# Input projection, seven-product section: weight half-sums moved from GpSimd to VectorE, with ScalarE order adjusted

A Trainium2 kernel in raw Bass, reviewed for correctness before it was run.

## The reference

~~~python
import jax, jax.numpy as jnp
from jax import lax
import numpy as np
D_MODEL = 1024
BATCH = 1
SEQ = 1024
DEPTH = 1
DEC_BATCH = 8
DEC_SEQ = 16
PAST_LEN = 512
CHUNK = 64
RMS_EPS = 1e-6
L2_EPS = 1e-6
A_HEADS = 8
A_HEAD_DIM = 64
A_WIDTH = A_HEADS * A_HEAD_DIM
A_PREV_CHUNKS = 8
A_REACH = A_PREV_CHUNKS * CHUNK
A_BAND = A_REACH + CHUNK
MAX_REL = 128
B_HEADS = 4
B_DK = 128
B_DV = 128
B_KW = B_HEADS * B_DK
B_VW = B_HEADS * B_DV
B_CONV_CH = 2 * B_KW + B_VW
CONV_WIDTH = 4
D_FF = 4 * D_MODEL
IN_SPLIT_SIZES = (A_WIDTH, A_WIDTH, A_WIDTH, B_CONV_CH, B_VW, B_HEADS, B_HEADS, D_MODEL, D_MODEL)
IN_COLS = sum(IN_SPLIT_SIZES)
kernel_name = "hybrid_chunkband_attn_gated_deltanet_step"
def _rms_norm(x, gain):
    xf = x.astype(jnp.float32)
    y = xf * lax.rsqrt(jnp.mean(jnp.square(xf), axis=-1, keepdims=True) + RMS_EPS)
    return (y * gain.astype(jnp.float32)).astype(x.dtype)
def _l2_normalize(x):
    xf = x.astype(jnp.float32)
    return xf * lax.rsqrt(jnp.sum(jnp.square(xf), axis=-1, keepdims=True) + L2_EPS)
def _rel_bias(rel_bias, rel):
    idx = jnp.clip(rel, -MAX_REL, MAX_REL) + MAX_REL
    return jnp.take(rel_bias.astype(jnp.float32), idx, axis=1)
def _band_attention_prompt(q, k, v, rel_bias):
    b, s, h, d = q.shape
    nc = s // CHUNK
    zeros = jnp.zeros((b, A_REACH, h, d), k.dtype)
    k_pad = jnp.concatenate([zeros, k], axis=1)
    v_pad = jnp.concatenate([zeros, v], axis=1)
    q_chunks = jnp.moveaxis(q.reshape(b, nc, CHUNK, h, d), 1, 0)
    t = jnp.arange(CHUNK)[:, None]
    m = jnp.arange(A_BAND)[None, :]
    bias = _rel_bias(rel_bias, t + A_REACH - m)
    scale = A_HEAD_DIM ** -0.5
    def one_chunk(args):
        c, qc = args
        start = c * CHUNK
        kb = lax.dynamic_slice_in_dim(k_pad, start, A_BAND, axis=1)
        vb = lax.dynamic_slice_in_dim(v_pad, start, A_BAND, axis=1)
        valid = jnp.arange(A_BAND) >= A_REACH - start
        sc = jnp.einsum('blhd,bmhd->bhlm', qc, kb, preferred_element_type=jnp.float32) * scale + bias
        sc = jnp.where(valid, sc, -jnp.inf)
        p = jax.nn.softmax(sc, axis=-1)
        return jnp.einsum('bhlm,bmhd->blhd', p.astype(vb.dtype), vb)
    out = lax.map(one_chunk, (jnp.arange(nc), q_chunks))
    return jnp.moveaxis(out, 0, 1).reshape(b, s, h, d)
def _band_attention_sample(q, k_all, v_all, rel_bias):
    t_len = q.shape[1]
    m_len = k_all.shape[1]
    past = m_len - t_len
    rel = jnp.arange(t_len)[:, None] + past - jnp.arange(m_len)[None, :]
    bias = _rel_bias(rel_bias, rel)
    sc = jnp.einsum('blhd,bmhd->bhlm', q, k_all, preferred_element_type=jnp.float32) * (A_HEAD_DIM ** -0.5) + bias
    p = jax.nn.softmax(sc, axis=-1)
    return jnp.einsum('bhlm,bmhd->blhd', p.astype(v_all.dtype), v_all)
def _causal_conv_silu(x_ext, conv_w):
    t_len = x_ext.shape[1] - (CONV_WIDTH - 1)
    y = x_ext[:, 0:t_len] * conv_w[0]
    for i in range(1, CONV_WIDTH):
        y = y + x_ext[:, i:i + t_len] * conv_w[i]
    return jax.nn.silu(y)
def _gated_delta_rule(q, k, v, g, beta, s0):
    f32 = jnp.float32
    b, t_len, h, dk = q.shape
    dv = v.shape[-1]
    L = CHUNK if t_len % CHUNK == 0 else t_len
    nc = t_len // L
    def chunks(x):
        x = x.astype(f32).reshape((b, nc, L, h) + x.shape[3:])
        return jnp.moveaxis(x, 3, 2)
    q = chunks(q) * (dk ** -0.5)
    k = chunks(k)
    v = chunks(v)
    g = chunks(g)
    beta = chunks(beta)
    gc = jnp.cumsum(g, axis=-1)
    tril = jnp.tril(jnp.ones((L, L), bool))
    strict = jnp.tril(jnp.ones((L, L), bool), -1)
    diff = gc[..., :, None] - gc[..., None, :]
    decay = jnp.where(tril, jnp.exp(jnp.where(tril, diff, 0.0)), 0.0)
    kk = jnp.einsum('bnhid,bnhjd->bnhij', k, k)
    a_mat = jnp.where(strict, beta[..., None] * kk * decay, 0.0) + jnp.eye(L, dtype=f32)
    rhs = jnp.concatenate([v * beta[..., None], k * (beta * jnp.exp(gc))[..., None]], axis=-1)
    sol = lax.linalg.triangular_solve(a_mat, rhs, left_side=True, lower=True, unit_diagonal=True)
    u = sol[..., :dv]
    w = sol[..., dv:]
    qk = jnp.einsum('bnhid,bnhjd->bnhij', q, k) * decay
    q_dec = q * jnp.exp(gc)[..., None]
    k_dec = k * jnp.exp(gc[..., -1:] - gc)[..., None]
    g_last = jnp.exp(gc[..., -1])
    def step(s, inp):
        u_c, w_c, qk_c, qd_c, kd_c, gl_c = inp
        v_new = u_c - jnp.einsum('bhld,bhde->bhle', w_c, s)
        o = jnp.einsum('bhld,bhde->bhle', qd_c, s) + jnp.einsum('bhij,bhje->bhie', qk_c, v_new)
        s = s * gl_c[..., None, None] + jnp.einsum('bhld,bhle->bhde', kd_c, v_new)
        return s, o
    xs = tuple(jnp.moveaxis(a, 1, 0) for a in (u, w, qk, q_dec, k_dec, g_last))
    s_fin, o = lax.scan(step, s0.astype(f32), xs)
    o = o.transpose(1, 0, 3, 2, 4).reshape(b, t_len, h, dv)
    return o, s_fin
def _layer(x, cache_k, cache_v, conv_buf, delta_s0,
           norm_mix_pre, w_in, rel_bias, conv_w, a_log, dt_bias, delta_norm_w,
           w_proj_a, w_proj_b, w_out, norm_mix_post, norm_mlp_pre, w_up, w_down, norm_mlp_post):
    b, t_len, _ = x.shape
    h = _rms_norm(x, norm_mix_pre)
    p = h @ w_in
    split_at = [int(i) for i in np.cumsum(IN_SPLIT_SIZES)[:-1]]
    qa, ka, va, qkv_b, z_b, a_b, b_b, gate_a, gate_b = jnp.split(p, split_at, axis=-1)
    qa = qa.reshape(b, t_len, A_HEADS, A_HEAD_DIM)
    ka = ka.reshape(b, t_len, A_HEADS, A_HEAD_DIM)
    va = va.reshape(b, t_len, A_HEADS, A_HEAD_DIM)
    if cache_k is None:
        oa = _band_attention_prompt(qa, ka, va, rel_bias)
        keep = min(A_REACH, t_len)
        new_k, new_v = ka[:, t_len - keep:], va[:, t_len - keep:]
    else:
        k_all = jnp.concatenate([cache_k.astype(ka.dtype), ka], axis=1)
        v_all = jnp.concatenate([cache_v.astype(va.dtype), va], axis=1)
        oa = _band_attention_sample(qa, k_all, v_all, rel_bias)
        new_k, new_v = ka, va
    x_ext = jnp.concatenate([conv_buf.astype(qkv_b.dtype), qkv_b], axis=1)
    new_conv = x_ext[:, -(CONV_WIDTH - 1):]
    c = _causal_conv_silu(x_ext, conv_w)
    qb, kb, vb = jnp.split(c, [B_KW, 2 * B_KW], axis=-1)
    qb = _l2_normalize(qb.reshape(b, t_len, B_HEADS, B_DK))
    kb = _l2_normalize(kb.reshape(b, t_len, B_HEADS, B_DK))
    vb = vb.reshape(b, t_len, B_HEADS, B_DV)
    g = -jnp.exp(a_log.astype(jnp.float32)) * jax.nn.softplus(a_b.astype(jnp.float32) + dt_bias.astype(jnp.float32))
    beta = jax.nn.sigmoid(b_b.astype(jnp.float32))
    ob, s_new = _gated_delta_rule(qb, kb, vb, g, beta, delta_s0)
    zb = z_b.reshape(b, t_len, B_HEADS, B_DV).astype(jnp.float32)
    ob = (_rms_norm(ob, delta_norm_w) * jax.nn.silu(zb)).astype(x.dtype).reshape(b, t_len, B_VW)
    y_a = oa.reshape(b, t_len, A_WIDTH) @ w_proj_a
    y_b = ob @ w_proj_b
    merged = jax.nn.sigmoid(gate_a) * y_a + jax.nn.sigmoid(gate_b) * y_b
    x = x + _rms_norm(merged @ w_out, norm_mix_post)
    h2 = _rms_norm(x, norm_mlp_pre)
    f = jnp.square(jax.nn.relu(h2 @ w_up)) @ w_down
    x = x + _rms_norm(f, norm_mlp_post)
    return x, new_k, new_v, new_conv, s_new.astype(x.dtype)
def setup_inputs(seed: int = 0) -> dict:
    key = jax.random.key(seed)
    ks = jax.random.split(key, 24)
    f32 = jnp.float32
    cache_len = min(A_REACH, PAST_LEN)
    def nrm(k, shape, scale):
        return jax.random.normal(k, shape, f32) * scale
    def gain(k, shape):
        return 1.0 + 0.02 * jax.random.normal(k, shape, f32)
    return {
        'x_prompt': nrm(ks[0], (BATCH, SEQ, D_MODEL), 1.0),
        'x_sample': nrm(ks[1], (DEC_BATCH, DEC_SEQ, D_MODEL), 1.0),
        'cache_attn_k': nrm(ks[2], (DEPTH, DEC_BATCH, cache_len, A_HEADS, A_HEAD_DIM), 1.0),
        'cache_attn_v': nrm(ks[3], (DEPTH, DEC_BATCH, cache_len, A_HEADS, A_HEAD_DIM), 1.0),
        'state_conv': nrm(ks[4], (DEPTH, DEC_BATCH, CONV_WIDTH - 1, B_CONV_CH), 1.0),
        'state_delta': nrm(ks[5], (DEPTH, DEC_BATCH, B_HEADS, B_DK, B_DV), B_DK ** -0.5),
        'norm_mix_pre': gain(ks[6], (DEPTH, D_MODEL)),
        'w_in': nrm(ks[7], (DEPTH, D_MODEL, IN_COLS), D_MODEL ** -0.5),
        'rel_bias': nrm(ks[8], (DEPTH, A_HEADS, 2 * MAX_REL + 1), 0.2),
        'conv_w': nrm(ks[9], (DEPTH, CONV_WIDTH, B_CONV_CH), CONV_WIDTH ** -0.5),
        'a_log': jnp.log(jax.random.uniform(ks[10], (DEPTH, B_HEADS), f32, 1.0, 16.0)),
        'dt_bias': nrm(ks[11], (DEPTH, B_HEADS), 0.1),
        'delta_norm_w': gain(ks[12], (DEPTH, B_DV)),
        'w_proj_a': nrm(ks[13], (DEPTH, A_WIDTH, D_MODEL), A_WIDTH ** -0.5),
        'w_proj_b': nrm(ks[14], (DEPTH, B_VW, D_MODEL), B_VW ** -0.5),
        'w_out': nrm(ks[15], (DEPTH, D_MODEL, D_MODEL), D_MODEL ** -0.5),
        'norm_mix_post': gain(ks[16], (DEPTH, D_MODEL)),
        'norm_mlp_pre': gain(ks[17], (DEPTH, D_MODEL)),
        'w_up': nrm(ks[18], (DEPTH, D_MODEL, D_FF), D_MODEL ** -0.5),
        'w_down': nrm(ks[19], (DEPTH, D_FF, D_MODEL), D_FF ** -0.5),
        'norm_mlp_post': gain(ks[20], (DEPTH, D_MODEL)),
    }
def reference(x_prompt, x_sample, cache_attn_k, cache_attn_v, state_conv, state_delta,
              norm_mix_pre, w_in, rel_bias, conv_w, a_log, dt_bias, delta_norm_w,
              w_proj_a, w_proj_b, w_out, norm_mix_post, norm_mlp_pre, w_up, w_down, norm_mlp_post):
    b = x_prompt.shape[0]
    yp, ys = x_prompt, x_sample
    pk, pv, pc, ps = [], [], [], []
    sk, sv, sc, ss = [], [], [], []
    for l in range(DEPTH):
        weights = (norm_mix_pre[l], w_in[l], rel_bias[l], conv_w[l], a_log[l], dt_bias[l], delta_norm_w[l],
                   w_proj_a[l], w_proj_b[l], w_out[l], norm_mix_post[l], norm_mlp_pre[l], w_up[l], w_down[l],
                   norm_mlp_post[l])
        conv0 = jnp.zeros((b, CONV_WIDTH - 1, B_CONV_CH), yp.dtype)
        s0 = jnp.zeros((b, B_HEADS, B_DK, B_DV), jnp.float32)
        yp, k1, v1, c1, s1 = _layer(yp, None, None, conv0, s0, *weights)
        ys, k2, v2, c2, s2 = _layer(ys, cache_attn_k[l], cache_attn_v[l], state_conv[l], state_delta[l], *weights)
        pk.append(k1); pv.append(v1); pc.append(c1); ps.append(s1)
        sk.append(k2); sv.append(v2); sc.append(c2); ss.append(s2)
    return (yp, ys, jnp.stack(pk), jnp.stack(pv), jnp.stack(pc), jnp.stack(ps),
            jnp.stack(sk), jnp.stack(sv), jnp.stack(sc), jnp.stack(ss))
_drawn_inputs = setup_inputs
def setup_inputs(seed=0):
    import zlib
    import numpy as np
    out = dict(_drawn_inputs(seed))
    spreads = {}
    factors = {'dt_bias': 3.915,
     'delta_norm_w': 37.28,
     'norm_mix_post': 10.265,
     'norm_mlp_pre': 37.399,
     'norm_mlp_post': 64.425,
     'rel_bias': 6.114,
     'cache_attn_k': 3.377}
    for name, (base, spread) in spreads.items():
        noise = np.random.default_rng([zlib.crc32(name.encode()), seed]).standard_normal(out[name].shape)
        drawn = base * np.exp(spread * noise) if base else spread * noise
        out[name] = __import__('jax').numpy.asarray(drawn.astype(out[name].dtype))
    for name, factor in factors.items():
        out[name] = (out[name] * factor).astype(out[name].dtype)
    return out
~~~

## The kernel before

This version passed the check below.

Parts that the change does not touch are left out, as marked.

~~~python
import math
from contextlib import ExitStack
import concourse.bass as bass
from concourse import mybir
ALU = mybir.AluOpType
ACT = mybir.ActivationFunctionType
AX = mybir.AxisListType
F32 = mybir.dt.float32
F32R = mybir.dt.float32r
P = 128
D = 1024
DC = D // P
TP = 1024
NB, TS = 8, 16
T = TP + NB * TS
NT = T // P
NPT = TP // P
TG, NTG = 384, T // 384
AH, AD = 8, 64
AW = AH * AD
REACH = 512
NR = 128
HB, DK = 4, 128
CW = 4
CONV = 3 * HB * DK
CC = CONV // P
FF = 4 * D
EPS = 1e-6
NEG = -1.0e30
COL_Z = 3 * AW + CONV
COL_AB = COL_Z + HB * DK
COL_GATE = COL_AB + 2 * HB
NSLAB = (COL_AB // P, 2 * D // P)
LEVELS = (1, 2, 4, 8, 16, 32)
WRING = 2
SLAB = 4 * DC * P
# ... lines 37 to 43 left out
def sems(env, tag, *names):
    made = [env.nc.alloc_semaphore(name=f"{tag}_{n}") for n in names]
# ... lines 46 to 51 left out
def weight_pipe(env, tag, memory):
    w = Env()
    w.raw, w.hi, w.lo = memory
    w.landed = sems(env, tag, *[f"w_landed{i}" for i in range(WRING)])
    w.hi_made, w.lo_made, w.prod = sems(env, tag, "w_hi_made", "w_lo_made", "prod")
    return w
def slab_memory(env, tag, c):
    return [[c.enter_context(env.nc.sbuf_tensor(f"{tag}_{kind}{i}", [P, DC, P], dt)) for i in range(WRING)]
            for kind, dt in (("w_raw", F32), ("w_hi", F32R), ("w_lo", F32R))]
def load_slab(sp, w, i, s, src):
    sp.wait_ge(w.lo_made, 2 * i + s + 1)
    sp.dma_start(w.raw[s][:, :, :], src).then_inc(w.landed[s], 16)
def split_hi(act, w, i, s, last=None):
    act.wait_ge(w.landed[s], 16 * i + 16)
    act.wait_ge(*(last or (w.prod, NTG * (2 * i + s + 1))))
    act.activation(w.hi[s][:, :, :], w.raw[s][:, :, :], ACT.Copy).then_inc(w.hi_made, 1)
# ... lines 68 to 82 left out
def stage_norm_in(env):
# ... lines 84 to 89 left out
    RING, HRING = 4, 6
    with ExitStack() as c:
        x = nc.alloc_sbuf_tensor_at("n_x", [P, NT, D], F32, offset=env.arena)
        junk = c.enter_context(nc.sbuf_tensor("n_junk", [P, D], F32))
        ss = c.enter_context(nc.sbuf_tensor("n_ss", [P, NT], F32))
        root = c.enter_context(nc.sbuf_tensor("n_root", [P, NT], F32))
        rstd = c.enter_context(nc.sbuf_tensor("n_rstd", [P, NT], F32))
        h = c.enter_context(nc.sbuf_tensor("n_h", [P, HRING, 4, P], F32))
        diag = c.enter_context(nc.sbuf_tensor("n_diag", [P, 2, P], F32))
        st = c.enter_context(nc.sbuf_tensor("n_state", [NB * (CW - 1), CONV], F32))
        own = [c.enter_context(nc.psum_tensor(f"n_ps{i}", [P, 512], F32)) for i in range(2)]
# ... lines 101 to 107 left out
        NV = 7
        w = env.w_in_pipe
        w_in = I["w_in"].rearrange("l (c p) n -> p (l c) n", p=P)
        AHEAD = 2
        SLAB_AT = (4, 5)
# ... lines 113 to 117 left out
        def gain(dve, g):
# ... lines 119 to 123 left out
            dve.tensor_tensor(h[:, g % HRING, :, :], ps[g % RING][:, :, :],
                              bc(env.gains[:, 0, 4 * half:4 * half + 4], 2, P), ALU.mult).then_inc(gained, 1)
        def split_low(eng, g):
            eng.wait_ge(hi_made, g + 1)
            eng.tensor_tensor(out_of(env.x_lo, g), h[:, g % HRING, :, :],
                              out_of(env.x_hi, g).bitcast(F32), ALU.subtract
                              ).then_inc(lo_odd if g % 2 else lo_even, 1)
        @block.sync
        def _(sp):
# ... lines 133 to 137 left out
            for t in range(1, NT):
                sp.dma_start(x[:, t, :], xp[t] if t < NPT else xs).then_inc(xl[t], 16)
                if t in SLAB_AT:
                    n = SLAB_AT.index(t)
                    sp.dma_start(w.raw[n][:, :, :], w_in[:, :, n * P:(n + 1) * P]).then_inc(w.landed[n], 16)
            sp.wait_ge(wab_clear, 1)
            sp.dma_start(env.wab[:, :, 0:2 * HB], w_in[:, :, COL_AB:COL_GATE]).then_inc(env.ab_land, 16)
# ... lines 145 to 155 left out
        def _(act):
            act.wait_ge(const, 1)
            for t in range(NT):
# ... lines 159 to 169 left out
                if t - 1 in SLAB_AT:
                    split_hi(act, w, 0, SLAB_AT.index(t - 1))
            for g in range(2 * (NT - AHEAD), 2 * NT):
                split(act, g)
# ... lines 174 to 198 left out
        def _(pool):
# ... lines 200 to 216 left out
            for t in range(NT):
                split_low(pool, 2 * t)
                if t + 1 in SLAB_AT:
                    split_lo(pool, w, 0, SLAB_AT.index(t + 1))
        @block.tensor
        def _(pe):
# ... lines 223 to 258 left out
def stage_in_proj(env):
    nc, I = env.nc, env.inp
    with ExitStack() as c:
# ... lines 262 to 266 left out
        ORDER = ([(i, "out") for i in (0, 1, 2)] + [(6, "conv"), (3, "out"), (7, "conv"), (4, "out"), (8, "conv"), (5, "out")]
                 + [x for n in (9, 10, 11) for x in ((n, "conv"), (n + 5, "out"))]
                 + [(i, "z") for i in (12, 13)] + [(i, "out") for i in range(17, sum(NSLAB) // 2)])
        KIND = [kind for _, kind in ORDER]
        def count(i, *kinds):
            return sum(kind in kinds for kind in KIND[:i])
        env.proj_sent = ([(sem, 16 * count(len(ORDER), "out")) for sem in sent]
                         + [(sem, 16 * count(len(ORDER), "conv", "z")) for sem in y_sent])
# ... lines 275 to 287 left out
        row_bank = c.enter_context(nc.psum_tensor("i_rows", [P, 512], F32))
# ... lines 289 to 291 left out
        pab_bank = c.enter_context(nc.psum_tensor("i_pab", [P, 512], F32))
# ... lines 293 to 295 left out
        NA, NZ = 3 * AW // P, COL_Z // P
        NS = sum(NSLAB)
        w_in = I["w_in"].rearrange("l (c p) n -> p (l c) n", p=P)
        HALF = NS // 2
        CREDIT = env.credit
        S0, S1 = 3, HALF - 1
        NM, NE = 9, 10
        SKIP = S1 - S0
        sprod, sev, usum, uhi_made, ulo_made, x_dve, x_act = sems(
            env, "i", "seven_products", "seven_read", "w_sums", "w_sums_hi", "w_sums_lo", "x_sums_dve", "x_sums_act")
        at = (nc.sbuf_base + 31) // 32 * 32
# ... lines 307 to 319 left out
        T_sum[4] = [nc.alloc_sbuf_tensor_at(f"i_t4_{kind}_sum", [P, DC, T], F32, offset=env.x_at + 4 * DC * T * n)[:, H0, G1]
                    for n, kind in enumerate(("hi", "lo"))]
        X = {1: x_part["11"], 2: x_part["21"], 3: x_part["22"], 4: T_[4], 5: T_[1], 6: T_[2], 7: T_[3]}
        TSUM = {3: (x_part["22"], x_part["12"], ALU.subtract), 1: (x_part["12"], x_part["11"], ALU.subtract),
                2: (T_[3], x_part["11"], ALU.add), 4: (T_[2], x_part["21"], ALU.subtract)}
        U, U_sum = {}, {}
        for k in (7, 5, 6, 3):
            (hi, _), (lo, U_sum[k]) = (low(f"i_u{k}_{kind}", [P, DC // 2, P]) for kind in ("hi", "lo"))
            U[k] = (hi, lo)
        w11, w12, w21, w22 = (w.raw[s_][:, h, :] for s_ in range(2) for h in (H0, H1))
        USUM = {7: (w11, w21, ALU.subtract), 5: (w21, w22, ALU.add), 6: (U_sum[5], w11, ALU.subtract),
                3: (w12, U_sum[6], ALU.subtract)}
        UORDER = (7, 5, 6, 3)
        PORDER = ("a", 1, 2, "b", 4, 6, 7, 5, 3)
# ... lines 334 to 336 left out
        RESTORE_AT = S1 - 3
        X_STEPS = ((1, 0, 0, ((3, 0),)), (1, 0, 1, ((3, 1),)), (1, 0, 2, ((3, 2),)), (1, 1, 0, ((1, 0),)),
# ... lines 339 to 342 left out
        X_TOTAL = {k: x_order.index((k, 2)) + 1 for k in TSUM}
        X_READY = {k: x_order.index((t, 3)) + 1 if t else 1 for k, t in ((4, 4), (5, 1), (6, 2), (7, 3), (3, None))}
        bank = {"a": row_bank, 1: pab_bank, 2: ps[0], "b": ps[1], 4: ps[2], 6: ps[3], 7: ps[4], 5: ps[5], 3: ps[1]}
        def cols(i, s):
            n = 2 * ORDER[i][0] + s
            first = n * P if n < NSLAB[0] else COL_GATE + (n - NSLAB[0]) * P
            return slice(first, first + P)
        def rows_of(i, s):
            n = 2 * ORDER[i][0] + s
            return slice(n * P, n * P + P)
        def seven(i, p):
            return sprod, NM * (i - S0) + p
        def read(i, e):
            return sev, NE * (i - S0) + e
        @block.sync
        def _(sp):
            for i in range(1, HALF):
                if i > S0:
                    sp.wait_ge(usum, 4 * (min(i, S1) - S0))
                for s in range(2):
                    load_slab(sp, w, i, s, w_in[:, :, cols(i, s)])
            qkv_end = 1 + max(i for i in range(HALF) if ORDER[i][0] < NA // 2)
            for s in range(2):
                sp.wait_ge(sent[s], 16 * count(qkv_end, "out"))
            sp.wait_ge(*seven(S1 - 1, NM))
            for dst, row, sem in ((env.v, 2 * AW, env.v_in), (env.k, AW, env.qk_in), (env.q, 0, env.qk_in)):
                sp.dma_start(dst[:, :, :], env.proj[row:row + AW, :].rearrange("(c p) t -> p c t", p=P)
                             ).then_inc(sem, 16)
        @block.gpsimd
        def _(pool):
            def w_sum(k):
                one, two, op = USUM[k]
                pool.tensor_tensor(U_sum[k], one, two, op).then_inc(usum, 1)
            def w_sum_lo(i, k):
                pool.wait_ge(uhi_made, 4 * (i - S0) + UORDER.index(k) + 1)
                pool.tensor_tensor(U[k][1], U_sum[k], U[k][0].bitcast(F32), ALU.subtract).then_inc(ulo_made, 1)
            for i in range(1, HALF):
                split_lo(pool, w, i, 0)
                if i != S0:
                    split_lo(pool, w, i, 1)
                if not S0 <= i < S1:
                    continue
                if i == S0:
                    pool.wait_ge(w.landed[1], 16 * i + 16)
                for e, k in enumerate(UORDER):
                    if i > S0:
                        pool.wait_ge(*seven(i - 1, PORDER.index(k) + 1))
                    if k in (6, 3):
                        pool.wait_ge(usum, 4 * (i - S0) + e)
                    w_sum(k)
                if i == S0:
                    split_lo(pool, w, i, 1)
                for k in UORDER:
                    w_sum_lo(i, k)
        @block.scalar
        def _(act):
            def slab_hi(i, s):
                if i <= S0:
                    split_hi(act, w, i, s)
                elif i <= S1:
                    split_hi(act, w, i, s, seven(i - 1, 2 * s + 3))
                else:
                    split_hi(act, w, i, s, (prod, NTG * (2 * (i - SKIP) + s + 1)))
            def x_sum_hi(k):
                act.wait_ge(x_dve, X_TOTAL[k])
                act.activation(T_[k][0], T_sum[k][1], ACT.Copy).then_inc(x_act, 1)
            def w_sum_hi(i, k):
                act.wait_ge(usum, 4 * (i - S0) + UORDER.index(k) + 1)
                act.activation(U[k][0], U_sum[k], ACT.Copy).then_inc(uhi_made, 1)
            def whole(i, s):
                if S0 <= i < S1:
                    act.wait_ge(*read(i, 10 - 2 * s))
                else:
                    at = i if i < S0 else i - SKIP
                    act.wait_ge(free, 3 * (2 * at + s) + 3 + CREDIT)
            def store(i, s):
                whole(i, s)
                act.dma_start(env.proj[rows_of(i, s), :], st[s][:, :]).then_inc(sent[s], 16)
            def silu(i, s):
                n = 2 * count(i, "conv", "z") + s
                if KIND[i] == "conv":
                    act.wait_ge(conv_c, n + 1)
                else:
# ... lines 426 to 428 left out
                act.dma_start(env.proj[rows_of(i, s), :], y[s][:, :]).then_inc(y_sent[s], 16)
            for s in range(2):
                split_hi(act, w, 1, s)
                store(0, s)
            act.wait_ge(tail, 2)
            act.activation(env.beta[:, :, :], env.ab[:, :, 1, :], ACT.Sigmoid).then_inc(gact, 1)
            act.activation(env.alog[:, :], env.alog[:, :], ACT.Exp).then_inc(gact, 1)
            act.wait_ge(gated, 3)
            act.activation(sp_e[:, :, :], sp_e[:, :, :], ACT.Exp, scale=-1.0).then_inc(gact, 1)
            act.wait_ge(gact, 3)
            act.activation(sp_e[:, :, :], sp_e[:, :, :], ACT.Ln, bias=1.0).then_inc(gact, 1)
            slab_hi(2, 0)
            store(1, 0)
            x_sum_hi(3)
            slab_hi(2, 1)
            store(1, 1)
            x_sum_hi(1)
            slab_hi(3, 0)
            store(2, 0)
            x_sum_hi(2)
            for k in UORDER:
                w_sum_hi(S0, k)
            slab_hi(3, 1)
            x_sum_hi(4)
            store(2, 1)
            for i in range(S0, S1):
                before = i > S0 and KIND[i - 1] != "out"
                slab_hi(i + 1, 0)
                if before:
                    silu(i - 1, 0)
                slab_hi(i + 1, 1)
                more = i + 1 < S1
                if more:
                    w_sum_hi(i + 1, 7)
                    w_sum_hi(i + 1, 5)
                if before:
                    silu(i - 1, 1)
                if KIND[i] == "out":
                    store(i, 1)
                if more:
                    w_sum_hi(i + 1, 6)
                if KIND[i] == "out":
                    store(i, 0)
                if more:
                    w_sum_hi(i + 1, 3)
                if i == RESTORE_AT + 1:
                    act.wait_ge(x_dve, len(x_order) + 3)
                    act.activation(R[0], R_sum[1], ACT.Copy).then_inc(x_act, 1)
            for i in range(S1, HALF):
                for s in range(2):
                    if i + 1 < HALF:
                        slab_hi(i + 1, s)
                    store(i, s)
            act.wait_ge(env.v_in, 16)
            act.wait_ge(env.qk_in, 32)
        @block.vector
        def _(dve):
            dve.sem_inc(free, CREDIT)
            for s in range(2):
                dve.memset(rp[s][:, 0:CW - 1], 0.0).then_inc(halo, 1)
            dve.tensor_reduce(strips[:, :], env.ident[:, :].rearrange("p (j c) -> p c j", j=4)[:, 0:2 * HB, :], AX.X, ALU.add
                              ).then_inc(ab_read, 1)
            def copied(i, s, g):
# ... lines 492 to 522 left out
            sums = 0
            def sum_step(one, two, op, out, out_sum, n, made):
                nonlocal sums
                if n < 2:
                    dve.wait_ge(x_dve, sums) if sums else None
                    dve.tensor_tensor(out_sum[n], one[n].bitcast(F32), two[n].bitcast(F32), op).then_inc(x_dve, 1)
                elif n == 2:
                    dve.wait_ge(x_dve, sums)
# ... lines 531 to 535 left out
            for i, s, g, todo in X_STEPS:
                copied(i, s, g)
                for k, n in todo:
                    sum_step(*TSUM[k], T_[k], T_sum[k], n, tuple(TSUM).index(k) + 1)
            def restore(n):
                if n == 0:
# ... lines 542 to 545 left out
            def part_of(i, s, g):
                if KIND[i] == "conv":
                    return rp[s][:, hist + g * TG:hist + (g + 1) * TG]
                return (st if KIND[i] == "out" else y)[s][:, g * TG:(g + 1) * TG]
            def y_free(i, s):
                k = count(i, "conv", "z")
                if k:
                    dve.wait_ge(y_sent[s], 16 * k)
            def last_group(i, s):
                dve.wait_ge(*seven(i, 3 * s + 1))
                src = bank["ab"[s]]
                if KIND[i] != "conv":
                    if KIND[i] == "out":
                        dve.wait_ge(sent[s], 16 * count(i, "out"))
                    else:
                        y_free(i, s)
                    dve.tensor_copy(part_of(i, s, 2), src[:, 0:TG]).then_inc(sev, 1)
                    return
                cc = 2 * count(i, "conv") + s
                rest = TP - 2 * TG
                if cc >= 2:
                    dve.wait_ge(conv_c, 2 * count(i, "conv"))
                dve.tensor_copy(rs[s][:, :, 0:hist], env.state_t[:, cc, :].rearrange("p (b w) -> p b w", w=hist)
                                ).then_inc(conv_in, 1)
                dve.tensor_copy(rp[s][:, hist + 2 * TG:hist + TP], src[:, 0:rest]).then_inc(conv_in, 1)
                dve.tensor_copy(rs[s][:, :, hist:], src[:, rest:TG].rearrange("p (b t) -> p b t", t=TS)
                                ).then_inc(sev, 1)
            def first_product(i):
                dve.wait_ge(*seven(i, 2))
                dve.tensor_copy(part_of(i, 0, 0), bank[1][:, 0:TG]).then_inc(sev, 1)
            def groups(i):
                def m(k):
                    return bank[k][:, 0:TG]
                c11, c12, c21, c22 = (part_of(i, s, g) for s in range(2) for g in range(2))
                dve.wait_ge(*seven(i, 6))
                dve.wait_ge(*read(i, 2))
                dve.tensor_tensor(c12, c11, m(6), ALU.add).then_inc(sev, 1)
                dve.wait_ge(*read(i, 4))
                dve.tensor_tensor(c11, c11, m(2), ALU.add).then_inc(sev, 1)
                dve.wait_ge(*seven(i, 7))
                dve.tensor_tensor(c21, c12, m(7), ALU.add).then_inc(sev, 1)
                dve.wait_ge(*seven(i, 8))
                dve.wait_ge(*read(i, 6))
                dve.tensor_tensor(c22, c21, m(5), ALU.add).then_inc(sev, 1)
                dve.wait_ge(*read(i, 7))
                dve.tensor_tensor(c21, c21, m(4), ALU.subtract).then_inc(sev, 1)
                dve.tensor_tensor(c12, c12, m(5), ALU.add).then_inc(sev, 1)
                dve.wait_ge(*seven(i, 9))
                dve.wait_ge(*read(i, 9))
                dve.tensor_tensor(c12, c12, m(3), ALU.add).then_inc(sev, 1)
            def convolved(i, s):
                n = 2 * count(i, "conv") + s
                dve.wait_ge(*read(i, NE))
                dve.wait_ge(conv_in, 2 * n + 2)
                dve.wait_ge(halo, 2)
                dve.tensor_copy(env.conv_tail[:, n, 0:hist], rp[s][:, TP:TP + hist]).then_inc(tail, 1)
                dve.tensor_copy(env.conv_tail[:, n, hist:].rearrange("p (b w) -> p b w", w=hist),
                                rs[s][:, :, TS:TS + hist]).then_inc(tail, 1)
                y_free(i, s)
                for j in range(CW):
                    for half in range(2):
                        if half == 0:
                            o, v = y[s][:, 0:TP], rp[s][:, j:j + TP]
                        else:
                            o = y[s][:, TP:].rearrange("p (b t) -> p b t", t=TS)
                            v = rs[s][:, :, j:j + TS]
                        wj = env.convw[:, j, n:n + 1]
                        if j == 0:
                            ins = dve.tensor_scalar(o, v, wj, None, ALU.mult)
                        else:
                            dve.wait_ge(conv_y, 6 * n + 2 * (j - 1) + half + 1)
                            ins = dve.scalar_tensor_tensor(out=o, in0=v, scalar=wj, in1=o,
                                                           op0=ALU.mult, op1=ALU.add)
                        if j < CW - 1:
                            ins.then_inc(conv_y, 1)
                        elif half == 1:
                            ins.then_inc(conv_c, 1)
            for i in range(S0, S1):
                before = i > S0 and KIND[i - 1] == "conv"
                if before:
                    convolved(i - 1, 0)
                last_group(i, 0)
                first_product(i)
                last_group(i, 1)
                if before:
                    convolved(i - 1, 1)
                groups(i)
# ... lines 633 to 635 left out
                if i == RESTORE_AT + 1:
                    restore(3)
            for i in range(S1, HALF):
                for s in range(2):
                    for g in range(NTG):
                        copied(i, s, g)
        @block.tensor
        def _(pe):
# ... lines 644 to 694 left out
            pe.wait_ge(tail, 2)
            for i in range(S0, S1):
                for s, mine in ((0, ((1, H0), (2, H1))), (1, ((4, H1),))):
                    pe.wait_ge(w.lo_made, 2 * i + s + 1 + WRING)
# ... lines 699 to 705 left out
                for k in (6, 7, 5, 3):
                    pe.wait_ge(ulo_made, 4 * (i - S0) + UORDER.index(k) + 1)
                    if i == S0 and k != 3:
                        pe.wait_ge(x_dve, X_READY[k])
                    bank_free(i, k)
                    block(U[k][0], U[k][1], X[k], bank[k])
            pe.wait_ge(*read(S1 - 1, NE))
            pe.wait_ge(x_dve, len(x_order) + 4)
            for i in range(S1, HALF):
                plain(i, i - SKIP)
def stage_attention(env):
    nc, I, O_ = env.nc, env.inp, env.out
    SC = AD ** -0.5
    KEYS = 5 * P
    STEP = AH + 1
    NU = NPT * STEP
    SR = 5
    HIST = CW - 1
    ROWS = (NB + 1) * HIST
# ... lines 725 to 735 left out
    with ExitStack() as c:
        def sb(name, shape):
            return c.enter_context(nc.sbuf_tensor("a_" + name, shape, F32))
# ... lines 739 to 744 left out
        FAR = KEYS - 2 * P
# ... lines 746 to 766 left out
        S = c.enter_context(nc.psum_tensor("a_S", [P, 1536], F32))
        TR = [c.enter_context(nc.psum_tensor(f"a_TR{i}", [P, 512], F32)) for i in range(2)]
        TT, TK, O = (c.enter_context(nc.psum_tensor(f"a_{name}", [P, 512], F32)) for name in ("TT", "TK", "O"))
        scratch = nc.dram_tensor("bias_ext", [AH, 3 * P], F32).ap()
        overlap = bass.AP(scratch.tensor, 0, [[1, P], [3 * P, AH], [1, 2 * P]])
        block = c.enter_context(nc.Block())
        PRE = ([("v", t) for t in range(NT)] + [("k", t) for t in range(NPT // 2, NT)]
               + [("tail", t) for t in range(CC // 4)] + [("bias", t) for t in range(AH // 2)])
        NPRE = len(PRE)
# ... lines 776 to 792 left out
        def first_col(h, n):
            return 0 if h % 2 == 0 else 1536 - n * P
        def scale(eng, u):
            x = s[u % SR][:, 0:keys_of(u)[2] * P if prompt(u) else KEYS]
            return eng.tensor_scalar(x, x, rinv[:, u % SR:u % SR + 1], None, ALU.mult)
        def values_at(st):
            b, h = divmod(st, STEP)
# ... lines 800 to 813 left out
        STEPS = NU + AH
        side = {}
        for st in range(STEPS):
            for kind, job in (("K", key_at(st)), ("X", result_at(st))):
                if job is not None:
                    side[kind, job] = len(side)
        @block.sync
# ... lines 821 to 863 left out
        def _(pool):
# ... lines 865 to 874 left out
            fresh(env.ones[:, :], 1.0)
            for k, L in enumerate((64, TS)):
                nb = P // L
                fresh(env.cum[:, k, :], 1.0)
# ... lines 879 to 890 left out
                sel(member, [[L, nb]], L - 1, -1)
            for k, s in enumerate(LEVELS):
                nb = P // (2 * s)
                fresh(env.level[:, k, :], 1.0)
# ... lines 895 to 913 left out
            pool.tensor_copy(bias_s[:, 0:FAR], bc(bias_s[:, FAR], 1, FAR)).then_inc(far_made, 1)
        def pre_read(eng, n, copy, sem):
            kind, t = PRE[n]
            eng.wait_ge(pre_made, n + 1)
            bank = banks[n % 4]
            if kind == "v":
# ... lines 920 to 928 left out
        def _(act):
# ... lines 930 to 947 left out
            for st in range(STEPS):
                if 0 <= st - 3 < NU:
                    turned(st - 3)
                if st < NU:
# ... lines 952 to 956 left out
                    act.activation(x, x, ACT.Exp, scale=-1.0, bias=nmax[:, st % SR:st % SR + 1],
                                   accum_out=rsum[:, st % SR:st % SR + 1]).then_inc(p_made, 1)
                if key_at(st) is not None:
                    key(key_at(st))
        @block.vector
        def _(dve):
# ... lines 963 to 1028 left out
            for st in range(STEPS):
                u = out_at(st)
                if u is not None:
                    out(u)
                if st < NU and (st % STEP % 2 == 0):
                    soft(st)
                if result_at(st) is not None:
                    stood(result_at(st))
                if st < NU and st % STEP % 2 == 0 and prompt(st):
                    soft(st + 1)
                if st + 1 < NU and not prompt(st + 1):
                    b = (st + 1) // STEP
                    if n_qd == 2:
# ... lines 1042 to 1052 left out
        def _(pe):
            for n, (kind, t) in enumerate(PRE):
                if n >= 4:
                    pe.wait_ge(pre_a if n % 2 == 0 else pre_d, (n - 4) // 2 + 1)
# ... lines 1057 to 1075 left out
            def scores_pair(u):
# ... lines 1077 to 1079 left out
                W = n * P
# ... lines 1081 to 1153 left out
            for st in range(STEPS):
                if st < NU:
                    if not prompt(st):
                        scores_stream(st)
                    elif st % STEP % 2 == 0:
                        scores_pair(st)
                if 0 <= st - 3 < NU:
                    turn(st - 3)
                if key_at(st) is not None:
                    turn_keys(key_at(st))
                if result_at(st) is not None:
                    turn_stream(result_at(st))
                u = values_at(st)
                if u is not None:
                    if prompt(u):
                        values_pair(u)
                    else:
                        values_stream(u)
def stage_delta(env):
    nc, I, O_ = env.nc, env.inp, env.out
    L = 64
    NC = NT * 2
    SAMPLE = 2
    GROUPS = [range(a, min(a + 4, NC)) for a in range(0, NC, 4)]
    NG = len(GROUPS)
# ... lines 1179 to 1185 left out
    STEPS = ["pair", "turn", "x0", "x0t"] + [f"{j}{x}" for j in range(1, len(LEVELS)) for x in "ab"] + ["solve"]
    def scan_places(g):
        out = {}
        ns = [n for n in GROUPS[g] if n >= SAMPLE]
        at = 0 if len(ns) == 4 or g + 1 == NG else 2
        for i, n in enumerate(ns):
            out.setdefault(STEPS[at + 2 * i], []).append(("scan", n, "read"))
            out.setdefault(STEPS[at + 2 * i + 1], []).append(("scan", n, "write"))
# ... lines 1194 to 1219 left out
    def schedule():
        out = [("grp", 0, "decay"), ("grp", 0, "sums"), ("grp", 0, "cols")]
        for g, mine in enumerate(GROUPS):
            more = between(g)
            for s in STEPS:
                out += [("prep", n, s) for n in mine if s in steps(n) and not (n == 1 and s == "solve")]
                out += more[s]
        last = GROUPS[-1]
# ... lines 1228 to 1230 left out
    SCHED = schedule()
    def has(eng, item):
        kind, n, s = item
        if kind == "grp":
            return {"decay": ("pool", "pe", "act"), "sums": ("pool" if n else "act", "pe", "dve"), "cols": ("pe", "act", "dve")}[s].count(eng)
        if kind == "prep":
            return {"pair": ("pe", "dve", "pool"), "turn": ("pe", "act", "dve", "pool"), "x0": ("pe", "dve"),
                    "x0t": ("pe", "act", "pool"), "solve": ("pe", "act")}.get(
                        s, ("pe", "act") if s.endswith("a") else ("pe", "dve")).count(eng)
        if kind == "scan":
            return {"read": ("pe", "dve", "act", "pool"), "write": ("pe", "dve"), "out": ("pe", "dve", "act")}[s].count(eng)
        if kind == "heads":
            return {"mask": ("pool",), "read": ("pe", "dve", "act", "pool"), "out": ("pe", "dve", "act"),
                    "spread": ("dve",), "write": ("pe", "dve")}[s].count(eng)
        return {"mean": ("dve", "act"), "norm": ("dve",)}.get(s, ("pe", "dve")).count(eng)
    place = {}
    for eng in ("pe", "act", "dve", "pool"):
        for kind in ("grp", "prep", "scan", "heads", "fin"):
            for i, item in enumerate(x for x in SCHED if x[0] == kind and has(eng, x)
                                     and not (eng in ("act", "pool") and x[2] in ("sums", "out"))):
                place[(eng, *item)] = i + 1
    sem = {}
    for eng, what in (("pe", "products"), ("act", "moved"), ("dve", "combined"), ("pool", "masked")):
        for kind in ("grp", "prep", "scan", "heads", "fin"):
            sem[eng, kind], = sems(env, "d", f"{kind}_{what}")
    def wait(e, eng, *item):
        e.wait_ge(sem[eng, item[0]], place[(eng, *item)])
    def did(eng, ins, item):
        ins.then_inc(sem[eng, item[0]], 1)
    shared = [x for x in SCHED if x[0] == "grp" or (x[0] == "fin" and x[2].startswith("turn"))]
    readers = {"decay": ("act",), "sums": ("dve",), "cols": ("act", "dve")}
    def shared_free(pe, item):
        i = shared.index(item)
        if i:
            for eng in readers.get(shared[i - 1][2], ("dve",)):
                wait(pe, eng, *shared[i - 1])
    c_in = sems(env, "d", "c_landed0", "c_landed1")
    z_in, sq_made, gates, gsum, gexp, cleared, dstep, osq, own, sent, mem4_made = sems(
# ... lines 1269 to 1272 left out
    with ExitStack() as c:
        def sb(name, shape):
            return c.enter_context(nc.sbuf_tensor("d_" + name, shape, F32))
        def at(name, shape, offset):
            return nc.alloc_sbuf_tensor_at("d_" + name, shape, F32, offset=offset)
        C = [env.c0, at("c1", [P, CC, 4 * L], env.c_at + 4 * CC * 4 * L)]
        top = env.c_at + 2 * 4 * CC * 4 * L
        o = [at(f"o{i}", [P, 4, 2, P], top + i * 4096) for i in range(2)]
        sq = [at(f"sq{i}", [P, HB, 4 * L], a) for i, a in enumerate((top + 2 * 4096, env.level_at))]
        t1 = at("t1", [P, 2, 2, P], top + 3 * 4096)
        assert top + 3 * 4096 + 2048 <= env.top
        z = sb("z", [P, HB, 4 * L])
        E = [sb(f"decay{i}", [P, 4, 2, L]) for i in range(2)]
        G = sb("g_cum", [P, 4, 2, L])
        KQ = [sb(f"kq{i}", [P, 2, 2, L]) for i in range(4)]
        M = [sb(f"m{i}", [P, len(LEVELS), 2, L]) for i in range(4)]
        X = [sb(f"x{i}", [P, 2, L]) for i in range(4)]
        DD = [sb(f"dd{i}", [P, 2, 2, L]) for i in range(4)]
# ... lines 1291 to 1294 left out
        QK = [sb(f"qk{i}", [P, 2, L]) for i in range(8)]
        WU = [sb(f"wu{i}", [P, 512]) for i in range(8)]
# ... lines 1297 to 1314 left out
        B = [c.enter_context(nc.psum_tensor(f"d_B{i}", [P, 512], F32)) for i in range(8)]
# ... lines 1316 to 1338 left out
        HEADQ = [(cc, p) for cc in range(2) for p in range(2)]
        @block.sync
        def _(sp):
# ... lines 1342 to 1355 left out
            for g in range(2, NG):
# ... lines 1357 to 1359 left out
                if g == 2:
                    for k, h in enumerate((0, 2, 1, 3)):
                        if k % 2 == 0:
                            wait(sp, "dve", "heads", 3, "write")
                        sp.dma_start(O_["sample_delta"][0, :, h].rearrange("b k v -> k b v"), sh[h][:, :, :]).then_inc(sent, 16)
                    for raw, sem_, m in ((env.raw[0], ahead0, 0), (env.raw[1], ahead1, 1)):
                        for k, name in enumerate(("w_proj_a", "w_proj_b")):
                            sp.dma_start(raw[:, 4 * k:4 * k + 4, :], I[name].rearrange("l (c p) n -> p (l c) n", p=P)[
                                :, :, m * P:(m + 1) * P]).then_inc(sem_, 16)
# ... lines 1369 to 1380 left out
        def _(pool):
            for item in SCHED:
                kind, n, s = item
                if not has("pool", item):
                    continue
                if kind == "grp" and s == "sums":
# ... lines 1387 to 1411 left out
                elif s == "pair":
# ... lines 1413 to 1416 left out
                    K = KQ[k][:, :, 1, :]
                    ins = pool.tensor_tensor(M[k][:, 0:2, :, :], bc(K, 1, 2), bc(env.levc[:, 0:2, :], 2, 2), ALU.mult)
                elif s == "x0t":
                    k, nl = slot(n), levels(n)
                    K = KQ[k][:, :, 1, :]
# ... lines 1422 to 1463 left out
        def _(act):
# ... lines 1465 to 1471 left out
            for item in SCHED:
                kind, n, s = item
                if not has("act", item):
                    continue
                if kind == "grp":
# ... lines 1477 to 1556 left out
        def _(dve):
# ... lines 1558 to 1572 left out
            for item in SCHED:
                kind, n, s = item
                if not has("dve", item):
                    continue
                if kind == "grp":
# ... lines 1578 to 1704 left out
        def _(pe):
# ... lines 1706 to 1711 left out
            XP = [(x, p) for p in range(2) for x in range(2)]
# ... lines 1713 to 1872 left out
def stage_tail(env):
    nc, I, O_ = env.nc, env.inp, env.out
    NP_, ND = FF // (2 * P), 2 * NT
    G4, XS, TS3 = 4, 4, 3
    SLABS = ([("m", 0), ("m", 1), ("w", 0), ("m", 2), ("w", 1), ("m", 3), ("w", 2), ("m", 4), ("m", 5), ("m", 6),
# ... lines 1878 to 1912 left out
    with ExitStack() as c:
# ... lines 1914 to 1925 left out
        HI = where
# ... lines 1927 to 1932 left out
        MH = where
        mh = at("merged_hi", [P, DC, T], F32R)
        rin = at("resid_in", [P, NT, D], offset=MH)
        ML = where
        ml = at("merged_lo", [P, DC, T], F32R)
        gain3 = at("gain3", [P, D], offset=ML)
        GT = where
# ... lines 1940 to 1957 left out
        B = [c.enter_context(nc.psum_tensor(f"t_B{i}", [P, 512], F32)) for i in range(8)]
# ... lines 1959 to 1974 left out
        MSTEP = [(m, g) for m in range(DC) for g in range(NTG)]
        NM = len(MSTEP)
        SPLIT_AT = {1: 2, 3: 3, 4: 4, 6: 5, 7: 6, 9: 7, 12: 8, 15: 9, 18: 10, 21: 11}
# ... lines 1978 to 2498 left out
def build(nc, inp, out):
    with ExitStack() as ctx:
        env = Env()
        env.nc, env.inp, env.out, env.sems = nc, inp, out, []
        def sb(name, shape, dt=F32, c=ctx):
            return c.enter_context(nc.sbuf_tensor(name, shape, dt))
# ... lines 2505 to 2507 left out
        env.proj = nc.dram_tensor("proj", [sum(NSLAB) * P, T], F32).ap()
        env.resid = nc.dram_tensor("resid", [NT, P, D], F32).ap()
# ... lines 2510 to 2519 left out
        with ExitStack() as mix:
# ... lines 2521 to 2539 left out
            with ExitStack() as qkv:
                with ExitStack() as xc:
# ... lines 2542 to 2547 left out
                    env.ps = [xc.enter_context(nc.psum_tensor(f"i_ps{i}", [P, 512], F32)) for i in range(2 * NTG)]
                    stage_norm_in(env)
                    env.q, env.k, env.v = (
                        qkv.enter_context(nc.sbuf_tensor(n, [P, 4, T], F32, side="right")) for n in ("q", "k", "v"))
# ... lines 2552 to 2556 left out
_INS = ['x_prompt', 'x_sample', 'cache_attn_k', 'cache_attn_v', 'state_conv', 'state_delta', 'norm_mix_pre', 'w_in',
        'rel_bias', 'conv_w', 'a_log', 'dt_bias', 'delta_norm_w', 'w_proj_a', 'w_proj_b', 'w_out', 'norm_mix_post',
        'norm_mlp_pre', 'w_up', 'w_down', 'norm_mlp_post']
_OUTS = {'y_prompt': (1, TP, D), 'y_sample': (NB, TS, D),
# ... lines 2561 to 2564 left out
def kernel(**inputs):
# ... lines 2566 to 2571 left out
    for name in _INS:
        a = _np.ascontiguousarray(inputs[name])
        arrays[f"in_{name}"] = a
        inp[name] = nc.dram_tensor(f"in_{name}", a.shape, _mybir.dt.from_np(a.dtype), kind="ExternalInput").ap()
    for name, shape in _OUTS.items():
        out[name] = nc.dram_tensor(f"out_{name}", shape, _mybir.dt.float32, kind="ExternalOutput").ap()
# ... lines 2578 to 2581 left out
~~~

## The change

GpSimd formed four weight sums per slab pair (`U_sum[7]`, `[5]`, `[6]`, `[3]`) on top of all the low-part subtractions, which made it the slow engine of the seven-product loop. The change keeps the sums of the first pair on GpSimd. The sums for pair `i + 1` move into VectorE's `groups(i)`, each placed after the product whose operand it overwrites has finished. ScalarE runs the gate silus of a finished "z" pair at the start of the next trip, and GpSimd waits for the sums that read `U_sum[5]` and `U_sum[6]` before it overwrites them.

~~~diff
--- before.py
+++ after.py
@@ -367,15 +367,19 @@
             sp.wait_ge(*seven(S1 - 1, NM))
             for dst, row, sem in ((env.v, 2 * AW, env.v_in), (env.k, AW, env.qk_in), (env.q, 0, env.qk_in)):
                 sp.dma_start(dst[:, :, :], env.proj[row:row + AW, :].rearrange("(c p) t -> p c t", p=P)
                              ).then_inc(sem, 16)
+        def w_sum(eng, i, k):
+            one, two, op = USUM[k]
+            if k in (6, 3):
+                eng.wait_ge(usum, 4 * (i - S0) + UORDER.index(k))
+            eng.tensor_tensor(U_sum[k], one, two, op).then_inc(usum, 1)
         @block.gpsimd
         def _(pool):
-            def w_sum(k):
-                one, two, op = USUM[k]
-                pool.tensor_tensor(U_sum[k], one, two, op).then_inc(usum, 1)
             def w_sum_lo(i, k):
                 pool.wait_ge(uhi_made, 4 * (i - S0) + UORDER.index(k) + 1)
+                if k in (5, 6):
+                    pool.wait_ge(usum, 4 * (i - S0) + {5: 3, 6: 4}[k])
                 pool.tensor_tensor(U[k][1], U_sum[k], U[k][0].bitcast(F32), ALU.subtract).then_inc(ulo_made, 1)
             for i in range(1, HALF):
                 split_lo(pool, w, i, 0)
                 if i != S0:
@@ -383,14 +387,10 @@
                 if not S0 <= i < S1:
                     continue
                 if i == S0:
                     pool.wait_ge(w.landed[1], 16 * i + 16)
-                for e, k in enumerate(UORDER):
-                    if i > S0:
-                        pool.wait_ge(*seven(i - 1, PORDER.index(k) + 1))
-                    if k in (6, 3):
-                        pool.wait_ge(usum, 4 * (i - S0) + e)
-                    w_sum(k)
+                    for k in UORDER:
+                        w_sum(pool, i, k)
                 if i == S0:
                     split_lo(pool, w, i, 1)
                 for k in UORDER:
                     w_sum_lo(i, k)
@@ -452,17 +452,21 @@
             x_sum_hi(4)
             store(2, 1)
             for i in range(S0, S1):
                 before = i > S0 and KIND[i - 1] != "out"
+                gates_done = before and KIND[i - 1] == "z"
+                if gates_done:
+                    silu(i - 1, 0)
+                    silu(i - 1, 1)
                 slab_hi(i + 1, 0)
-                if before:
+                if before and not gates_done:
                     silu(i - 1, 0)
                 slab_hi(i + 1, 1)
                 more = i + 1 < S1
                 if more:
                     w_sum_hi(i + 1, 7)
                     w_sum_hi(i + 1, 5)
-                if before:
+                if before and not gates_done:
                     silu(i - 1, 1)
                 if KIND[i] == "out":
                     store(i, 1)
                 if more:
@@ -583,17 +587,27 @@
                 dve.wait_ge(*read(i, 4))
                 dve.tensor_tensor(c11, c11, m(2), ALU.add).then_inc(sev, 1)
                 dve.wait_ge(*seven(i, 7))
                 dve.tensor_tensor(c21, c12, m(7), ALU.add).then_inc(sev, 1)
+                if i + 1 < S1:
+                    for x in range(2):
+                        dve.wait_ge(w.landed[x], 16 * (i + 1) + 16)
+                    dve.wait_ge(ulo_made, 4 * (i - S0) + 4)
+                    w_sum(dve, i + 1, 7)
                 dve.wait_ge(*seven(i, 8))
                 dve.wait_ge(*read(i, 6))
                 dve.tensor_tensor(c22, c21, m(5), ALU.add).then_inc(sev, 1)
                 dve.wait_ge(*read(i, 7))
                 dve.tensor_tensor(c21, c21, m(4), ALU.subtract).then_inc(sev, 1)
                 dve.tensor_tensor(c12, c12, m(5), ALU.add).then_inc(sev, 1)
+                if i + 1 < S1:
+                    w_sum(dve, i + 1, 5)
+                    w_sum(dve, i + 1, 6)
                 dve.wait_ge(*seven(i, 9))
                 dve.wait_ge(*read(i, 9))
                 dve.tensor_tensor(c12, c12, m(3), ALU.add).then_inc(sev, 1)
+                if i + 1 < S1:
+                    w_sum(dve, i + 1, 3)
             def convolved(i, s):
                 n = 2 * count(i, "conv") + s
                 dve.wait_ge(*read(i, NE))
                 dve.wait_ge(conv_in, 2 * n + 2)
~~~

## The check

The check is the build for the chip, then a run in the instruction-level simulator with its race detector on. The run must end, and the outputs must be finite and agree with the reference within bounds. The ways it can end:

A. it passes
B. a data race: two accesses to the same memory (SBUF, PSUM or DRAM) that nothing orders, a PSUM bank conflict among them
C. a semaphore race: a wait that different increments can meet, or an increment or clear that is not ordered with a wait and can change what the wait sees
D. deadlock or hang: instructions wait on each other for ever, whether the build finds the cycle, the simulator stops, or the run times out
E. NaN or inf turns up in an output or on the way
F. wrong values: finite, but they differ from the reference by more than the check allows
G. a read of memory that was never written or still holds another tile's data, or an access out of bounds
H. the build refuses the kernel: no space, an operand or instruction that the hardware rules do not allow, or a check of the builder such as low-precision accumulation
I. the chip stops the program with an error

## The review, before the run

Constants: `HALF` = 22, `S0` = 3, `S1` = 21. Pairs 3, 5, 7, 9, 11 and 13 are conv, 15 and 16 are z, and the rest are out.

**U buffers against TensorE.** `U_sum[k]` shares memory with the low operand `U[k][1]`, so sum `k` for pair `i+1` must follow product `k` of pair `i`. `PORDER` puts 6, 7, 5, 3 at counts 6, 7, 8, 9.
- Sum 7 follows `dve.wait_ge(*seven(i, 7))`.
- Sums 5 and 6 follow `seven(i, 8)`.
- Sum 3 follows `seven(i, 9)`.

The high parts are safe by the same chain, because `w_sum_hi` waits on `usum`.

**In-place low parts.** Sum 6 reads `U_sum[5]` and sum 3 reads `U_sum[6]`, while GpSimd overwrites both. GpSimd used to make all of these sums itself; VectorE now makes those of the later pairs, so GpSimd needs a wait. `{5: 3, 6: 4}[k]` waits for exactly the increments made by sum 6 and sum 3. `U_sum[7]` and `U_sum[3]` have no other sum as reader. VectorE's own read-after-write is covered by `eng.wait_ge(usum, 4 * (i - S0) + UORDER.index(k))`.

**Raw slabs.** VectorE waits `w.landed[x]` at `16 * (i + 1) + 16`, the count after load `i+1`. That is the count ScalarE's `split_hi` uses for the same slab. Load `i+2` waits `usum` at `4 * (i + 2 - S0)`, so all four sums of `i+1` have read the slab. The load of pair 21 waits for 72. GpSimd makes 4 and VectorE makes 4 × 17 = 68, which gives 72.

**`usum` with two producers.** GpSimd makes increments 1 to 4. `w_sum_lo(S0, 6)` waits for 4 before it can raise `ulo_made`, and VectorE waits `ulo_made` at 4 before its first increment. The two producers are therefore ordered, and no early wait can be met by the wrong one. `uhi_made` and `ulo_made` keep a single producer each.

**Cycles.** This is the place that deserves the least trust, because ScalarE's `w_sum_hi(i+1, ·)` now depends on VectorE reaching `groups(i)`.
- Trip 16, z after z: `last_group(16, 1)` waits `y_sent[1]` at 16 × 7 = 112, which needs `silu(15, 1)`. In the old order that silu stands behind `w_sum_hi(17, 7)`, which waits `usum` 57. VectorE makes that only after `last_group(16, 1)`, so the old order would hang. The `gates_done` branch runs both silus first. They need only reads of pair 15, made in `groups(15)`, so the cycle is gone.
- Conv trips keep the old order. Every conv is followed by an out pair, and of the stores `last_group` then waits only on `sent` from earlier out pairs. `convolved(i-1, 1)` needs `y_sent` of the conv before that, whose silu was issued two trips earlier.
- Out after out (18 to 20): both stores of pair `i-1` wait only for counts made in `groups(i-1)`, so VectorE's `sent` wait at trip `i` is met.
- VectorE's wait for slab `i+1` needs `split_lo(i, s)` and the sums of `i`. Both come from earlier work and do not need the rest of `groups(i)`.
- `ulo_made` at `4 * (i - S0) + 4` needs `w_sum_hi(i, 3)`, issued in ScalarE's previous trip or before the loop for pair 3.
- Trip 19: ScalarE's restore wait comes after `w_sum_hi(20, 3)`, and VectorE issues sum 3 before `restore(3)`.
- Trip 20 makes no sums on either side.

**Safe in a line each.**
- `sev` counts are unchanged, since the sums do not increment it, so every `read(i, e)` still matches.
- The sums touch no PSUM.
- All operands are FP32 in SBUF, [128, 4, 128], starting at partition 0, so moving them to VectorE is legal.
- The arithmetic and its order are the same as before.
- First-pair ordering on GpSimd (`landed[1]`, sums, then `split_lo(…, 1)`) is preserved.
- The q/k/v loads still follow the last product, `seven(S1 - 1, NM)`, by which time all sums are long finished.

The elided body of `silu` for z, and `restore`, cannot be read directly. The visible uses give no sign that either depends on the moved work.

Chances: A 87%, B 4%, C 2%, D 4%, E 0.5%, F 1%, G 0.5%, H 0.7%, I 0.3%.

Forecast: A

## The result

The version passed the check. It also gave the right result on a Trainium2 chip.

## An earlier try

An earlier version of this change deadlocked:

~~~text
DeadlockException: Deadlock detected!
simulate(): machine quiescent with 34 timeline(s) still parked — deadlock:
  core 0 I-1369: parked on SemWait { wait: SyncWait { sync_type: semaphore, id: 151, ant_name: Some("i_w_sums"), wait_mode: sem_ge_imm, wait_value: Some(57), wait_reg: None }, receive_overhead_ns: 8 }
  core 0 I-1371: parked on DeviceAcquire { device: Engine { engine: Activation, component: WAIT_STAGE }, role: OTHER, parts: DeviceParts { mask: 65535, mode: 0 } }
  core 0 I-1373: parked on DeviceAcquire { device: Engine { engine: Activation, component: WAIT_STAGE }, role: OTHER, parts: DeviceParts { mask: 65535, mode: 0 } }
  core 0 I-1375: parked on DeviceAcquire { device: Engine { engine: Activation, component: WAIT_STAGE }, role: OTHER, parts: DeviceParts { mask: 65535, mode: 0 } }
  core 0 I-2256: parked on SemWait { wait: SyncWait { sync_type: semaphore, id: 137, ant_name: Some("i_y_sent1"), wait_mode: sem_ge_imm, wait_value: Some(112), wait_reg: None }, receive_overhead_ns: 7 }
  core 0 I-2258: parked on DeviceAcquire { device: Engine { engine: DVE, component: WAIT_STAGE }, role: OTHER, parts: DeviceParts { mask: 65535, mode: 0 } }
[cut]
~~~

From that version to this one:

~~~diff
--- before.py
+++ after.py
@@ -447,27 +447,31 @@
             store(2, 0)
             x_sum_hi(2)
             for k in UORDER:
                 w_sum_hi(S0, k)
             slab_hi(3, 1)
             x_sum_hi(4)
             store(2, 1)
             for i in range(S0, S1):
                 before = i > S0 and KIND[i - 1] != "out"
+                gates_done = before and KIND[i - 1] == "z"
+                if gates_done:
+                    silu(i - 1, 0)
+                    silu(i - 1, 1)
                 slab_hi(i + 1, 0)
-                if before:
+                if before and not gates_done:
                     silu(i - 1, 0)
                 slab_hi(i + 1, 1)
                 more = i + 1 < S1
                 if more:
                     w_sum_hi(i + 1, 7)
                     w_sum_hi(i + 1, 5)
-                if before:
+                if before and not gates_done:
                     silu(i - 1, 1)
                 if KIND[i] == "out":
                     store(i, 1)
                 if more:
                     w_sum_hi(i + 1, 6)
                 if KIND[i] == "out":
                     store(i, 0)
                 if more:
                     w_sum_hi(i + 1, 3)
~~~

## Which parts matter

Each of these was run through the same check:

- the change without its part at lines 587 to 587 (from `dve.wait_ge(*seven(i, 8))`) of the kernel before: failed with a data race ("RaceCondition: Single-core race (core 0) / READ(i_w_raw1) without proper synchronization with prior op WRITE(i_w_raw1) that updates i_w_landed1 to 80, but this READ only waited on i_w_landed1 >= 64. The prior op is SDMA packets on HWDGE queue of SP (qSPDynamicHW) engines 0,1,2,3,4,5,6,7,8,9,10,11,12,13,14,15 (#27 on engine 0). / Prior Instruction I-684 :  SP DMACopy wait:S[i_w_lo_made]>=10 out=[dt.float32@i_w_raw1_set:[[1024, 128], [128, 8], [1, 128]]] in=[dt.float32@in_w_in_set+896:[[5640, 128], [721920, 8], [1, 128]]] queue=qSPDynamicHW mode=Copy oob_i")

## Why

The version passes because each sum moved to VectorE sits behind the loads it reads and the product that frees the buffer it overwrites, and because ScalarE no longer holds back a store that VectorE needs before it can make those sums.

**The deadlock of the earlier try.** The two parked waits give their trips by counting.
- `w_sum_hi(i, k)` waits `usum` at `4 * (i - S0) + UORDER.index(k) + 1`. With `S0` = 3 and k = 7, a value of 57 means pair 17, so ScalarE stands in trip 16.
- `y_free(16, 1)` waits `y_sent[1]` at 16 × 7 = 112, for six conv pairs and z pair 15. VectorE therefore stands in `last_group(16, 1)`.

On ScalarE, in the old order of trip 16, `w_sum_hi(i + 1, 7)` comes first and `silu(i - 1, 1)` after it. On VectorE, `last_group(i, 1)` comes first and `groups(i)`, with `w_sum(dve, i + 1, 7)`, after it.

GpSimd supplies 4 increments of `usum` and VectorE's trips 3 to 15 supply 13 × 4 = 52, which makes 56. The 57th is sum 7 of trip 16. ScalarE waits for that increment, and VectorE waits for the store that stands behind ScalarE's wait.

The present version runs `silu(i - 1, 0)` and `silu(i - 1, 1)` first when `gates_done` holds. Pair 15 was finished in `groups(15)`, so the cycle is open.

The conv trips keep the old order safely. `convolved(i - 1, 1)` waits for the store of the conv pair before, which ScalarE issued two trips earlier. The `last_group` of the out pair that follows waits on `sent`, not on `y_sent`.

**Raw slabs.** In the run without the inserted block, the race is on `i_w_raw1`. The write brings `i_w_landed1` to 80 = 16 × 4 + 16, which is pair 4. Its own wait, `i_w_lo_made` >= 10 = 2 × 4 + 1 + 1, names the same load. The read was ordered only up to 64, the load of pair 3.

The reader's line is not in the printed text. The first VectorE sum left in code order is sum 5 for pair 4, whose operands `w21` and `w22` both lie in slab 1. So the wait `dve.wait_ge(w.landed[x], 16 * (i + 1) + 16)` is needed for slab 1, and ScalarE's own wait for the slab does not cover VectorE. Sums 7, 6 and 3 read slab 0 in the same way, but the run did not name it.

**U buffers.** Low parts share memory with the sums, so sum k of pair `i + 1` must follow product k of pair `i`. `PORDER` makes those counts 7, 8, 6 and 9 for k = 7, 5, 6 and 3, and the waits on `seven(i, 7)`, `seven(i, 8)` and `seven(i, 9)` cover them.

GpSimd overwrites `U_sum[5]` and `U_sum[6]`, which sums 6 and 3 read on another engine. The waits at offsets `{5: 3, 6: 4}` name exactly those two sums. An offset one smaller would let the overwrite start while VectorE may still be reading (not run).

**VectorE's own order.** Sum 6 reads what sum 5 has just written. `eng.wait_ge(usum, 4 * (i - S0) + UORDER.index(k))` stands between them. The Trainium skill's page "VectorE: DVE Perf Modes" says program order alone does not make such a read safe (removal not run).

**What is not settled.** The part left out held both `landed` waits, the `ulo_made` wait and sum 7 together. Its race speaks for the slab wait; whether the `ulo_made` wait is needed by itself was not run. The two GpSimd waits were not removed in any run. The body of `silu` for a z pair is not printed.

## On a chip

The version also gave the right result on a Trainium2 chip, so correctness there is confirmed for the run made. Its speed is left open: the moved sums have two SBUF inputs, and the Trainium skill's page "SBUF — State Buffer" says such a VectorE instruction contends with GpSimd instructions that read SBUF. No timing is shown.

## The review in hindsight

The forecast was right, and the deciding step was the cycle check of trip 16. The review wrote that "the old order would hang", and named `usum` 57 and `y_sent[1]` at 112 as the two waits. The earlier try parked on exactly those semaphores and values. The review then argued, with part of `silu` for a z pair not printed, that `gates_done` removes the cycle, and went on to the conv and out trips instead of taking the branch as a fix for everything.

The slab paragraph holds as well. It tied VectorE's wait to `16 * (i + 1) + 16`, the count after that pair's load. The run without the block raced on a load that brings the count to 80, read by an engine ordered only up to 64.

The count of 4 + 68 = 72 increments in the slab paragraph and the order between the two producers in the `usum` paragraph agree with the pass, though no run tested them separately.

## What to carry to other kernels

When work moves to another in-order engine, write down for each trip what that engine waits for before the moved work, and what the consumer still has queued behind its new wait; check the trips where two special kinds stand next to each other, as z after z does here. Give the new engine a wait that covers each load it reads, either on the load itself or, as GpSimd's `split_lo` does with `w.hi_made`, on an increment made by an engine that had waited for that load, since an older engine's wait on the same load does not by itself order it. Count the semaphore to the exact trip: here 57 and 112 identified the cycle.
